# A change to a kernel

A Trainium2 kernel in Tile for eight cores. Each change is traced through the code before it is run; then its result is given, and at the end why.

## The inputs

From the reference program:

~~~python
D_MODEL = 1024
BATCH = 1
SEQ = 1024
DEPTH = 1
CTX_LEN = 256
GRID_W = 64
D_RNN = 1024
N_LRU_BLOCKS = 16
LRU_BLOCK = D_RNN // N_LRU_BLOCKS
CONV_W = 4
LRU_C = 8.0
N_HEADS = 16
HEAD_DIM = 64
D_NA = N_HEADS * HEAD_DIM
WIN_R = 8
WIN_C = 16
QBLK_C = 16
KBLK_C = 32
ROPE_BASE = 10000.0
N_EXPERTS = 16
D_EXPERT = 2048
EC_CAPACITY = 2
IN_SIZES = (D_RNN, D_RNN, D_NA, D_NA, D_NA, D_MODEL, D_MODEL)
N_IN = sum(IN_SIZES)
EPS = 1e-6
NEG_INF = -1e30
kernel_name = 'hybrid_rglru_natten_ecmoe_dit_layer'
_drawn_inputs = setup_float32
def setup_float32(seed: int = 0) -> dict:
    key = jax.random.key(0)
    ks = jax.random.split(key, 24)
    f32 = jnp.float32
    def nrm(k, shape, fan_in):
        return jax.random.normal(k, shape, f32) * (fan_in ** -0.5)
    def small(k, shape):
        return 0.02 * jax.random.normal(k, shape, f32)
    u = jax.random.uniform(ks[14], (DEPTH, 2, D_RNN), f32, minval=0.9, maxval=0.999)
    p = u ** (1.0 / LRU_C)
    lam = jnp.log(p) - jnp.log1p(-p)
    return {
        'x': jax.random.normal(ks[0], (BATCH, SEQ, D_MODEL), f32),
        'c': jax.random.normal(ks[1], (BATCH, D_MODEL), f32),
        'ctx': jax.random.normal(ks[2], (BATCH, CTX_LEN, D_MODEL), f32),
        'c_ctx': jax.random.normal(ks[3], (D_MODEL,), f32),
        'w_mod': nrm(ks[4], (DEPTH, D_MODEL, 6 * D_MODEL), D_MODEL),
        'b_mod': small(ks[5], (DEPTH, 6 * D_MODEL)),
        'w_in': nrm(ks[6], (DEPTH, D_MODEL, N_IN), D_MODEL),
        'b_in': small(ks[7], (DEPTH, N_IN)),
        'conv_w': nrm(ks[8], (DEPTH, CONV_W, D_RNN), CONV_W),
        'conv_b': small(ks[9], (DEPTH, D_RNN)),
        'lru_wa': nrm(ks[10], (DEPTH, 2, N_LRU_BLOCKS, LRU_BLOCK, LRU_BLOCK), LRU_BLOCK),
        'lru_ba': small(ks[11], (DEPTH, 2, D_RNN)),
        'lru_wi': nrm(ks[12], (DEPTH, 2, N_LRU_BLOCKS, LRU_BLOCK, LRU_BLOCK), LRU_BLOCK),
        'lru_bi': small(ks[13], (DEPTH, 2, D_RNN)),
        'lru_lambda': lam,
        'na_rpb': 0.1 * jax.random.normal(ks[15], (DEPTH, N_HEADS, 2 * WIN_R - 1, 2 * WIN_C - 1), f32),
        'w_proj_rnn': nrm(ks[16], (DEPTH, D_RNN, D_MODEL), D_RNN),
        'w_proj_na': nrm(ks[17], (DEPTH, D_NA, D_MODEL), D_NA),
        'w_out': nrm(ks[18], (DEPTH, D_MODEL, D_MODEL), D_MODEL),
        'w_router': nrm(ks[19], (DEPTH, D_MODEL, N_EXPERTS), D_MODEL),
        'w_exp_gate': nrm(ks[20], (DEPTH, N_EXPERTS, D_MODEL, D_EXPERT), D_MODEL),
        'w_exp_up': nrm(ks[21], (DEPTH, N_EXPERTS, D_MODEL, D_EXPERT), D_MODEL),
        'w_exp_down': nrm(ks[22], (DEPTH, N_EXPERTS, D_EXPERT, D_MODEL), D_EXPERT),
        'final_norm': 1.0 + small(ks[23], (D_MODEL,)),
    }
def setup_float32(seed=0):
    import zlib
    import numpy as np
    out = dict(_drawn_inputs(seed))
    spreads = {}
    factors = {'lru_ba': 22.211, 'lru_bi': 8.0, 'na_rpb': 23.407, 'final_norm': 8.725}
    for name, (base, spread) in spreads.items():
        noise = np.random.default_rng([zlib.crc32(name.encode()), seed]).standard_normal(out[name].shape)
        drawn = base * np.exp(spread * noise) if base else spread * noise
        out[name] = __import__('jax').numpy.asarray(drawn.astype(out[name].dtype))
    for name, factor in factors.items():
        out[name] = (out[name] * factor).astype(out[name].dtype)
    return out
def setup_inputs():
    return {k: jnp.asarray(v).astype(jnp.bfloat16) for k, v in setup_float32(0).items()}
~~~

## The kernel

This version passes the check below. Parts that the changes do not touch are left out, as marked.

~~~python
from contextlib import ExitStack
import ml_dtypes
import numpy as np
import concourse.bass as bass
from concourse import mybir
from concourse.libnrt import PhysicalAddress, get_dma_mask_from_physical, logical_to_physical_core_id
from concourse.kernels.custom_comms.mesh import (
    tile_mesh_allgather_device,
    tile_mesh_alltoall_device,
)
F32 = mybir.dt.float32
BF16 = mybir.dt.bfloat16
AF = mybir.ActivationFunctionType
ALU = mybir.AluOpType
AX = mybir.AxisListType
GROUPS = [list(range(8))]
KS = (0, 8, 24, 32)
TY = (0, 1, 1, 2)
ALL3 = ("core_a", "core_b", "hbm")
def input_shard_spec():
    return {
        "conv_w": (None, None, ALL3),
# ... lines 23 to 74 left out
def kernel(tc, ins, outs):
    nc = tc.nc
    V, S, G, T, SP = nc.vector, nc.scalar, nc.gpsimd, nc.tensor, nc.sync
# ... lines 78 to 84 left out
    rpb_d = nc.dram_tensor("rpb_pad", [1, 1088], BF16)
    tw_d = nc.dram_tensor("tw_scr", [16, 3 * 38 * 32], BF16)
    xg_d = nc.dram_tensor("xg_scr", [1024, 1024], BF16)
    def mms(out_ap, pairs):
        n = len(pairs)
        for i, (l, r) in enumerate(pairs):
            T.matmul(out_ap, lhsT=l, rhs=r, start=(i == 0), stop=(i == n - 1))
    with (
# ... lines 93 to 96 left out
    ):
        def psS(name="psS"):
            return PS.tile([128, 2, 512], F32, name=name, tag="S", bufs=2)
        def psM(shape, dt=F32, name="psM"):
            return PS.tile(shape, dt, name=name, tag="mm", bufs=3)
        def ps1(shape, dt=F32, name="ps1"):
            return PS.tile(shape, dt, name=name, tag="sm", bufs=1)
        def flat(ap):
            return ap.rearrange("p a b -> p (a b)")
        cnt = [0]
        def at(kb, shape, dt=BF16, name="t", bufs=None):
            cnt[0] += 1
            kw = {} if bufs is None else {"bufs": bufs, "tag": name}
            nm = f"{name}_{cnt[0]}" if bufs is None else name
            return M.tile(shape, dt, name=nm, offset=int(kb * 1024), **kw)
        SLOTS = [8 * i for i in range(8)] + [98 + 8 * i for i in range(5)] + [64 + 8 * i for i in range(4)]
        def warm(n):
            pw_ = ps1([128, 384], name="warm")
            for _ in range(n):
                T.matmul(pw_[:], lhsT=ident, rhs=cst[:], start=True, stop=True)
        def slot(i):
            return at(SLOTS[i], [128, 8, 512], name="w")
        cst = K.tile([128, 384], BF16, name="cst")
# ... lines 120 to 122 left out
        prm = K.tile([128, 24], F32, name="prm")
        prm2 = K.tile([128, 6], F32, name="prm2")
        mod1 = K.tile([128, 8, 4], F32, name="mod1")
        mod2 = K.tile([128, 8, 4], F32, name="mod2")
        yrT = K.tile([128, 8, 128], BF16, name="yrT")
        ynT = K.tile([128, 8, 128], BF16, name="ynT")
        sgT = K.tile([128, 8, 256], BF16, name="sgT")
        wrt = K.tile([128, 8, 16], BF16, name="wrt")
        ones = K.tile([128, 128], BF16, name="ones")
        V.memset(ones[:], 1.0)
        if True:
            prmb = K.tile([128, 24], BF16, name="prmb")
            prmm = K.tile([128, 6], BF16, name="prmm")
            ccb = K.tile([128, 8, 2], BF16, name="ccb")
            win = at(84, [128, 8, 7, 128], name="win")
            JC = {0: (0, 0), 2: (0, 1), 4: (0, 2), 6: (0, 3), 7: (0, 4), 1: (1, 0), 3: (1, 1), 5: (1, 2)}
# ... lines 139 to 141 left out
            def xT(j, c0, n):
                return xTg[:, c0 // 128:(c0 + n) // 128, j, :]
            def cT(j, c0, n):
                return cTt[JC[j][0]][:, JC[j][1], c0:c0 + n]
# ... lines 146 to 148 left out
            wmv = ins["w_mod"][0].rearrange("(p j) (s n) -> p j s n", j=8, s=6)
            SP.dma_start(out=ccb[:, :, 0], in_=ins["c"][0].rearrange("(p j) -> p j", j=8))
            S.dma_start(out=ccb[:, :, 1], in_=ins["c_ctx"][:].rearrange("(p j) -> p j", j=8))
            S.dma_start(
# ... lines 153 to 156 left out
            V.memset(lw[:], 0.0)
            zrow = at(157.5, [1, 1088], name="zrow")
            tw = at(159.75, [16, 3, 38, 32], name="tw")
            V.memset(zrow[:], 0.0)
            V.memset(tw[:, :, 0:4, :], 0.0)
            V.memset(tw[:, :, 34:38, :], 0.0)
            qz = [at(180 + 2 * h, [128, 2, 4, 8, 16], name=f"qz{h}") for h in range(2)]
            V.memset(qz[0][64:128], 0.0)
            V.memset(qz[1][0:64], 0.0)
            epst = K.tile([128, 1], F32, name="epst")
            V.memset(epst[:], 1e-6)
            def xload(i):
                src = ins["x"][0, i * 128:(i + 1) * 128, :] if i < 8 else ins["ctx"][0, (i - 8) * 128:(i - 7) * 128, :]
                SP.dma_start(out=xraw[i][:], in_=src)
            xo = at(122, [128, 1024], name="xo")
            SP.dma_start(out=xo[:], in_=ins["x"][0, bass.ds(pid * 128, 128), :])
            for s in range(2):
                SP.dma_start(out=wm[:, :, s, :], in_=wmv[:, :, s, bass.ds(pid * 128, 128)])
            SP.dma_start(out=cst[:], in_=cst_d[:])
            SP.dma_start(out=zrow[:, 64:64 + 930], in_=ins["na_rpb"][0].rearrange("(o h) r c -> o (h r c)", o=1))
            winv = ins["w_in"][0].rearrange("(j p) (s n) -> p j s n", p=128, s=7)
            def wload(s):
                SP.dma_start(out=win[:, :, s, :], in_=winv[:, :, s, bass.ds(pid * 128, 128)])
            wload(1)
            xload(8)
# ... lines 182 to 190 left out
            cth = K.tile([128, 16], F32, name="cth")
            ccf = ccb[:].rearrange("p j v -> p (j v)")
            S.activation(out=cth[:], in_=ccf, func=AF.Tanh, scale=0.5)
            sqd = K.tile([128, 1], F32, name="sqd")
            S.activation(out=sqd[:], in_=epst[:], func=AF.Sqrt)
            V.scalar_tensor_tensor(out=cth[:], in0=cth[:], scalar=1.0, in1=ccf, op0=ALU.add, op1=ALU.mult)
            cs = K.tile([128, 8, 2], BF16, name="cs")
# ... lines 198 to 200 left out
            ss = K.tile([128, 10], F32, name="ss")
            rs = K.tile([128, 10], F32, name="rs")
            sd = K.tile([128, 10], F32, name="sd")
            def stat(src, i, eng):
                junk = at(118 + 2 * (i % 2), [128, 1024], name=f"junk{i % 2}", bufs=1)
                if eng is S:
                    S.activation(out=junk[:], in_=src[:], func=AF.Square, accum_out=ss[:, i:i + 1])
                else:
                    V.tensor_tensor_reduce(
                        out=junk[:], in0=src[:], in1=src[:], scale=1.0, scalar=0.0,
                        op0=ALU.mult, op1=ALU.add, accum_out=ss[:, i:i + 1],
                    )
            pm = ps1([128, 4], name="pm")
            mine1 = K.tile([128, 4], F32, name="mine1")
# ... lines 215 to 228 left out
            wload(3)
            SP.dma_start(out=rpb_d[:], in_=zrow[:])
            JJ = {0: 0, 2: 0, 4: 0, 6: 0, 7: 0, 1: 1, 3: 1, 5: 1}
            def mod_ev(dst, src, j, v):
                if JJ[j] == 0:
                    V.tensor_scalar(out=dst, in0=src, scalar1=mod1[:, j, 2 + v:3 + v], scalar2=mod1[:, j, v:v + 1], op0=ALU.mult, op1=ALU.add)
                else:
                    S.activation(out=dst, in_=src, func=AF.Identity, scale=mod1[:, j, 2 + v:3 + v], bias=mod1[:, j, v:v + 1])
            stat(xraw[8], 8, S)
            for j in range(8):
                V.tensor_scalar(out=xTo[:, j, :], in0=pto_[:, j, :], scalar1=mod1[:, j, 2:3], scalar2=mod1[:, j, 0:1], op0=ALU.mult, op1=ALU.add)
            tile_mesh_allgather_device(tc, xTg[:].rearrange("p r j t -> p r (j t)"), flat(xTo[:]), "R p f -> S p R f", replica_groups=GROUPS)
            for g in range(2):
                ps_ = slice(64 * g, 64 * g + 64)
                SP.dma_start(out=lw[ps_, 0:2, 64 * g:64 * g + 64], in_=ins["lru_wa"][0, :, g].rearrange("d i j -> i d j"))
                SP.dma_start(out=lw[ps_, 2:4, 64 * g:64 * g + 64], in_=ins["lru_wi"][0, :, g].rearrange("d i j -> i d j"))
            trig = at(138, [128, 2048], name="trig")
            G.tensor_copy(out=trig[0:1, 0:1], in_=xTo[0:1, 0, 0:1])
            SP.dma_start(out=trig[:], in_=trig_d[:])
            for ty in range(3):
                src = bass.AP(rpb_d, 64 + (0, -8, -16)[ty], [[1, 16], [31, 30], [1, 32]])
                SP.dma_start(out=tw[:, ty, 4:34, :], in_=src)
            for s in range(2, 6):
                SP.dma_start(out=wmB[:, :, s - 2, :], in_=wmv[:, :, s, bass.ds(pid * 128, 128)])
            wload(2)
            wload(4)
            SP.dma_start(out=tw_d[:], in_=tw[:].rearrange("p t h k -> p (t h k)"))
            maskt = at(153, [128, 2, 3, 384], name="maskt")
            SP.dma_start(out=maskt[:].rearrange("p a b c -> p (a b c)"), in_=mask_d[:])
            bias = at(144, [128, 2, 6, 384], name="bias")
            for half in range(2):
                for ty in range(3):
                    off = 1216 * ty + 32 * (4 if half == 0 else 0)
                    for h in range(2):
                        src = bass.AP(tw_d, off + 480 * h, [[32, 8], [3648, 16], [1, 384]])
                        SP.dma_start(out=bias[:, half, 2 * ty + h, :], in_=src)
                    if half * 3 + ty in (0, 2, 4):
                        wload({0: 0, 2: 5, 4: 6}[half * 3 + ty])
            wt = {}
            def wtloads(tok):
                for nm in ("w_proj_rnn", "w_proj_na", "w_out"):
                    for hh in range(2):
                        wt[nm, hh] = slot(len(wt))
                        G.tensor_copy(out=wt[nm, hh][0:1, 0, 0:1], in_=tok)
                        SP.dma_start(out=wt[nm, hh][:], in_=ins[nm][0].rearrange("(j p) n -> p j n", p=128)[:, :, 512 * hh:512 * hh + 512])
                SP.dma_start(out=wrt[:], in_=ins["w_router"][0].rearrange("(j p) e -> p j e", p=128))
                loadc(0, 2)
            echunks = {}
            def eload(key, t_):
                e, part, a, b = key
                if part == "d":
                    src = ins["w_exp_down"][0, e].rearrange("(k p) d -> p k d", p=128)[:, 8 * b:8 * b + 8, 512 * a:512 * a + 512]
                else:
                    nm = "w_exp_gate" if part == "g" else "w_exp_up"
                    src = ins[nm][0, e].rearrange("(j p) f -> p j f", p=128)[:, :, 512 * a:512 * a + 512]
                SP.dma_start(out=t_[:], in_=src)
                echunks[key] = t_
            order = []
# ... lines 287 to 291 left out
            CSLOT = [6, 7] + list(range(8, 17)) + list(range(0, 6)) + [6, 7] + list(range(8, 13))
            def loadc(lo, hi, tok=None):
                for n in range(lo, hi):
                    t_ = slot(CSLOT[n])
                    if tok is not None:
                        G.tensor_copy(out=t_[0:1, 0, 0:1], in_=tok)
                    eload(order[n], t_)
# ... lines 299 to 304 left out
            for k in range(2):
# ... lines 306 to 309 left out
                for q_ in range(4):
                    j = 4 * k + q_
                    mod_ev(cT(j, 0, 256), flat(pt[:, q_]), j, 1)
            warm(8)
            def zmm(ps_ap, s, src, c0, n):
                o = ps_ap.rearrange("p (a b) -> p a b", b=128) if src is xT else ps_ap
                mms(o, [(win[:, j, s, :], src(j, c0, n)) for j in range(8)])
            hb = K.tile([128, 4], F32, name="hb")
            sp4 = K.tile([128, 2], F32, name="sp4")
            nsp4 = K.tile([128, 2], F32, name="nsp4")
            bq = K.tile([128, 1], F32, name="bq")
# ... lines 321 to 335 left out
            vcT = at(175, [128, 256], name="vcT")
            yna = at(191, [128, 8, 128], name="yna")
            ynr = flat(yna[:]).rearrange("p (r c) -> p r c", c=64)
            kTr = kT[:].rearrange("p (r c) -> p r c", c=64)
            sg = at(187, [128, 8, 256], name="sg")
            hbg = K.tile([128, 2], F32, name="hbg")
            V.tensor_scalar(out=hbg[:], in0=prm[:, 5:7], scalar1=0.5, scalar2=None, op0=ALU.mult)
            yrnn = at(193, [128, 8, 128], name="yrnn")
            gts = {}
            def zev(s, src, c0, n, dst, scale=None, bias_=None, act=False):
                p = psM([128, n], name="pz")
                zmm(p[:], s, src, c0, n)
                if s == 1 or act:
                    kw = {} if scale is None else {"scale": scale}
                    S.activation(out=dst, in_=p[:], func=AF.Identity, bias=prm[:, s:s + 1] if bias_ is None else bias_, **kw)
                elif scale is None:
                    V.tensor_scalar(out=dst, in0=p[:], scalar1=prm[:, s:s + 1], scalar2=None, op0=ALU.add)
                else:
                    V.tensor_scalar(out=dst, in0=p[:], scalar1=prm[:, s:s + 1], scalar2=scale, op0=ALU.add, op1=ALU.mult)
            def qk_a(which, c):
                nat = at(167, [128, 512], name="nat", bufs=2)
                if which == 0:
                    zev(2, xT, 512 * c, 512, nat[:], 0.125, bq[:], act=True)
                else:
                    zev(3, xT, 512 * c, 512, nat[:])
                return nat
            def qk_b(which, c, nat):
# ... lines 363 to 365 left out
                p2 = psM([128, 512], name="prot")
                T.matmul(p2[:], lhsT=rotm, rhs=nat[:], start=True, stop=True)
                V.tensor_tensor(out=m1[:], in0=nat[:], in1=trig[:, cs_], op=ALU.mult)
                V.tensor_tensor(out=m2[:], in0=p2[:], in1=trig[:, 1024 + 512 * c:1536 + 512 * c], op=ALU.mult)
# ... lines 370 to 378 left out
            def conv(src, s0, d0, n):
                p = psM([128, n], name="pconv")
                mms(p[:], [(dg[:, k, :], src[:, s0 + k:s0 + k + n]) for k in range(4)])
                V.tensor_scalar(out=xc[:, d0:d0 + n], in0=p[:], scalar1=prm[:, 11:12], scalar2=None, op0=ALU.add)
            def lgate(gi, d):
                g_ = at((110, 105)[gi], [128, 1280], F32 if gi == 0 else BF16, name=f"gt{gi}", bufs=2)
                p = psS("pgate")
                p2 = psM([128, 256], name="pgate2")
                for c in range(2):
                    T.matmul(p[:, c, :], lhsT=lw[:, gi * 2 + d, :], rhs=xc[:, 256 * d + 512 * c:256 * d + 512 * c + 512], start=True, stop=True)
                T.matmul(p2[:], lhsT=lw[:, gi * 2 + d, :], rhs=xc[:, 256 * d + 1024:256 * d + 1280], start=True, stop=True)
                S.activation(out=g_[:, 0:1024], in_=flat(p[:]), func=AF.Tanh, scale=0.5, bias=hb[:, gi * 2 + d:gi * 2 + d + 1])
                S.activation(out=g_[:, 1024:1280], in_=p2[:], func=AF.Tanh, scale=0.5, bias=hb[:, gi * 2 + d:gi * 2 + d + 1])
                gts[d, gi] = g_
            def coef(d):
                a_ = at(120, [128, 1280], F32, name="a_", bufs=2)
                th = at(130, [128, 1280], name="th", bufs=2)
                S.activation(out=a_[:], in_=gts[d, 0][:], func=AF.Exp, scale=nsp4[:, d:d + 1], bias=nsp4[:, d:d + 1])
                S.activation(out=th[:], in_=gts[d, 0][:], func=AF.Tanh, scale=sp4[:, d:d + 1], bias=sp4[:, d:d + 1])
                G.tensor_tensor(out=gts[d, 0][:], in0=a_[:], in1=a_[:], op=ALU.mult)
                gts[d, 2], gts[d, 3] = a_, th
            def igate(d):
                V.scalar_tensor_tensor(out=gts[d, 1][:], in0=gts[d, 1][:], scalar=1.0, in1=xc[:, 256 * d:256 * d + 1280], op0=ALU.add, op1=ALU.mult)
# ... lines 402 to 411 left out
            def maskadd(half, tys=(0, 1, 2)):
                for ty in tys:
                    (G if half == 0 else V).tensor_tensor(
                        out=bias[:, half, ty * 2:ty * 2 + 2, :], in0=bias[:, half, ty * 2:ty * 2 + 2, :],
                        in1=maskt[:, half, ty:ty + 1, :].broadcast_to([128, 2, 384]), op=ALU.add,
                    )
# ... lines 418 to 420 left out
            mine2 = K.tile([128, 4], F32, name="mine2")
# ... lines 422 to 465 left out
            def scan(d, lo=0, hi=1280):
                a_, th, o = gts[d, 2], gts[d, 3], gts[d, 0]
                if d == 0:
                    sl_, ini = slice(lo, hi), o[:, lo - 1:lo]
                else:
                    sl_ = slice(1279 - lo, None if hi == 1280 else 1279 - hi, -1)
                    ini = o[:, 1280 - lo:1281 - lo] if lo else None
                V.tensor_tensor_scan(out=o[:, sl_], data0=a_[:, sl_], data1=th[:, sl_], initial=ini if lo else 0.0, op0=ALU.mult, op1=ALU.add)
# ... lines 474 to 494 left out
            def gate_step(n):
                for _ in range(n):
# ... lines 497 to 503 left out
                    if j == 7:
# ... lines 505 to 509 left out
                        )
            def yrnn_out():
                hs = gts[0, 2]
                G.tensor_tensor(out=hs[:, 0:1024], in0=gts[0, 0][:, 256:1280], in1=gts[1, 0][:, 0:1024], op=ALU.add)
                G.tensor_tensor(out=flat(yrnn[:]), in0=hs[:, 0:1024], in1=ygl[:], op=ALU.mult)
                tile_mesh_alltoall_device(tc, yrT[:], yrnn[:], replica_groups=GROUPS)
            st = {}
            def stA(it):
# ... lines 518 to 521 left out
                sc = psS("sc")
                T.matmul(sc[:, 0, 0:320], lhsT=qv, rhs=kv[:, 0:10, :], start=True, stop=False)
                T.matmul(sc[:, 1, 64:320], lhsT=qv, rhs=kcT[:], start=True, stop=True)
                T.matmul(sc[:, 1, 0:64], lhsT=qv, rhs=kv[:, 10:12, :], start=True, stop=False)
                T.matmul(sc[:, 0, 0:320], lhsT=ident, rhs=bt[:, 0:320], start=False, stop=True)
                T.matmul(sc[:, 1, 0:64], lhsT=ident, rhs=bt[:, 320:384], start=False, stop=True)
                nm = K.tile([128, 1], F32, name="nm", tag="nm", bufs=4)
                V.tensor_reduce(out=nm[:], in_=sc[:, :, 0:320], axis=AX.XY, op=ALU.max, negate=True)
                st[it] = [sc, nm, None]
            def stE(it):
                sc, nm, _ = st[it]
                P = at(158, [128, 640], name="P", bufs=3)
                sm = K.tile([128, 1], F32, name="sm", tag="sm", bufs=4)
                S.activation(out=P[:].rearrange("p (a b) -> p a b", a=2), in_=sc[:, :, 0:320], func=AF.Exp, bias=nm[:], accum_out=sm[:])
                st[it] = [P, sm, None]
            def stB(it):
                P, sm, _ = st[it]
                pt = psM([128, 640], BF16, name="ptp")
                for b in range(5):
                    T.transpose(pt[:, 128 * b:128 * b + 128], P[:, 128 * b:128 * b + 128], ident)
                PT = at(161.75, [128, 640], name="PT", bufs=3)
                if it % 4 == 0 or (it >= 7 and it % 2 == 0):
                    V.tensor_copy(out=PT[:], in_=pt[:])
                else:
                    S.copy(out=PT[:], in_=pt[:])
                st[it][2] = PT
            def stC(it):
                half, j, h = it // 8, (it // 2) % 4, it % 2
                _, sm, PT = st[it]
                ri = K.tile([128, 1], F32, name="ri", tag="ri", bufs=4)
# ... lines 552 to 562 left out
            def stD(it):
                half, j = it // 8, (it // 2) % 4
                if True:
                    pt = psM([128, 128], BF16, name="pto")
                    T.transpose(pt[:], st["osb", it // 2][:], ident)
                    V.tensor_copy(out=ynr[:, 8 * half:8 * half + 8, 16 * j:16 * j + 16], in_=pt[:].rearrange("p (r c) -> p r c", c=16)[:, ::-1, ::-1])
            g1b = at(167, [128, 1024], name="g1b")
            g2b = at(169, [128, 1024], name="g2b")
            mod2b = K.tile([128, 8, 4], BF16, name="mod2b")
            wrs = K.tile([128, 8, 16], BF16, name="wrs")
            brt = K.tile([128, 16], F32, name="brt")
            def gbc(dst, s, hh):
                pb = psM([128, 512], name="pb")
                for r in range(4):
                    T.matmul(pb[:, 128 * r:128 * r + 128], lhsT=mod2b[:, 4 * hh + r, s:s + 1].broadcast_to([128, 128]), rhs=ident, start=True, stop=True)
                S.copy(out=dst[:, 512 * hh:512 * hh + 512], in_=pb[:])
            def router_prep():
                V.tensor_copy(out=mod2b[:], in_=mod2[:])
                for j in range(8):
                    V.tensor_scalar(out=wrs[:, j, :], in0=wrt[:, j, :], scalar1=mod2[:, j, 2:3], scalar2=None, op0=ALU.mult)
                pbr = psM([128, 16], name="pbr")
                mms(pbr[:], [(mod2b[:, j, 1:2].broadcast_to([128, 128]), wrt[:, j, :]) for j in range(8)])
                V.tensor_copy(out=brt[:], in_=pbr[:])
            pas = []
            def proj_rnn(mh):
                if mh == 0:
                    pas.append(psS("pa"))
                for m in range(4):
                    mms(pas[0][:, mh, 128 * m:128 * m + 128], [(wt["w_proj_rnn", mh][:, k, 128 * m:128 * m + 128], yrT[:, k, :]) for k in range(8)])
            def proj_rnn_out():
                pa = pas.pop()
                for mh in range(2):
                    ta = at(171 + 2 * mh, [128, 512], F32, name="ta")
                    V.tensor_tensor(out=ta[:].rearrange("p (a b) -> p a b", b=128), in0=pa[:, mh].rearrange("p (a b) -> p a b", b=128), in1=sgT[:, 4 * mh:4 * mh + 4, 0:128], op=ALU.mult)
                    pas.append(ta)
            extra = {
                1: lambda: scan(1, 0, 320), 2: lambda: scan(1, 320, 640), 3: lambda: scan(1, 640, 960), 4: lambda: scan(1, 960, 1280),
                6: lambda: (yrnn_out(), loadc(2, 6, yrnn[0:1, 0, 0:1])),
                16: lambda: tile_mesh_alltoall_device(tc, sgT[:], sg[:], replica_groups=GROUPS),
            }
            gsteps = [2] * 16
            for it in range(24):
                if 4 <= it <= 19:
                    stC(it - 4)
                if 1 <= it <= 16:
                    stE(it - 1)
                if 2 <= it <= 17:
# ... lines 610 to 616 left out
                if it in extra:
                    extra[it]()
            tile_mesh_alltoall_device(tc, ynT[:], yna[:], replica_groups=GROUPS)
            proj_rnn(0)
            proj_rnn(1)
            router_prep()
            proj_rnn_out()
        if True:
            xown = at(138, [128, 1024], BF16, name="xown")
            fnb = at(140, [128, 1024], BF16, name="fnb")
            identf = at(142, [128, 1153], F32, name="identf")
            iota_t = identf[:, 128:1152]
            iota_p = identf[:, 1152:1153]
            G.tensor_copy(out=xown[0:1, 0:1], in_=yna[0:1, 0, 0:1])
            SP.dma_start(out=xown[:], in_=ins["x"][0, bass.ds(pid * 128, 128), :])
            SP.dma_start(out=identf[:], in_=identf_d[:])
            loadc(6, 11, yna[0:1, 0, 0:1])
            mixT = at(147, [128, 8, 128], name="mixT")
            for mh in range(2):
                pn = psM([128, 512], name="pn")
                for m in range(4):
                    mms(pn[:, 128 * m:128 * m + 128], [(wt["w_proj_na", mh][:, k, 128 * m:128 * m + 128], ynT[:, k, :]) for k in range(8)])
                tn = at(175, [128, 512], F32, name="f5", bufs=2)
                V.tensor_tensor(out=tn[:].rearrange("p (a b) -> p a b", b=128), in0=pn[:].rearrange("p (a b) -> p a b", b=128), in1=sgT[:, 4 * mh:4 * mh + 4, 128:256], op=ALU.mult)
                V.tensor_tensor(out=flat(mixT[:, 4 * mh:4 * mh + 4, :]), in0=pas[mh][:], in1=tn[:], op=ALU.add)
            gbc(g1b, 0, 0)
            gbc(g1b, 0, 1)
            x1 = at(155, [128, 1024], F32, name="x1")
            sq = K.tile([128, 4], F32, name="sq")
            pw = K.tile([128, 1], F32, name="pw")
            V.memset(pw[:], -0.5)
            sqn = K.tile([128, 5], F32, name="sqn")
# ... lines 649 to 653 left out
            def xpose(qd):
                hh = qd // 2
                if qd % 2 == 0:
                    ptx[hh] = psS("ptx")[:].rearrange("p a b -> p (a b)").bitcast(BF16)
                for j in (2 * qd, 2 * qd + 1):
                    T.transpose(ptx[hh][:, 128 * (j % 4):128 * (j % 4) + 128], xb[:, 128 * j:128 * j + 128], ident)
                if qd == 1:
                    S.copy(out=flat(xhT[:, 0:4, :]), in_=ptx[0][:, 0:512])
            for qd in range(4):
                c_ = slice(256 * qd, 256 * qd + 256)
                po = psM([128, 256], name="pout")
                mms(po[:], [(mixT[:, k, :], wt["w_out", qd // 2][:, k, 256 * (qd % 2):256 * (qd % 2) + 256]) for k in range(8)])
                V.tensor_tensor(out=x1[:, c_], in0=po[:], in1=g1b[:, c_], op=ALU.mult)
                V.tensor_tensor(out=xb[:, c_], in0=x1[:, c_], in1=xown[:, c_], op=ALU.add)
                junk = at(195, [128, 256], name="junk2")
                S.activation(out=junk[:], in_=xb[:, c_], func=AF.Square, scale=1.0 / 32, accum_out=sqn[:, qd:qd + 1])
                if qd >= 2:
                    xpose(qd - 2)
            xpose(2)
            xpose(3)
            V.tensor_copy(out=flat(xhT[:, 4:8, :]), in_=ptx[1][:, 0:512])
            V.tensor_reduce(out=sq[:, 0:1], in_=sqn[:], axis=AX.X, op=ALU.add)
            r2 = K.tile([128, 1], F32, name="n2rs")
            G.tensor_tensor(out=r2[:], in0=sq[:, 0:1], in1=pw[:], op=ALU.pow)
            pl = ps1([128, 16], name="pl")
            mms(pl[:], [(xhT[:, j, :], wrs[:, j, :]) for j in range(8)])
            lg = K.tile([128, 16], F32, name="lg")
            V.scalar_tensor_tensor(out=lg[:], in0=pl[:], scalar=r2[:], in1=brt[:], op0=ALU.mult, op1=ALU.add)
            lm = K.tile([128, 1], F32, name="lm")
            V.tensor_reduce(out=lm[:], in_=lg[:], axis=AX.X, op=ALU.max, negate=True)
            ex = K.tile([128, 16], F32, name="ex")
            es = K.tile([128, 1], F32, name="es")
# ... lines 686 to 689 left out
            er = K.tile([128, 1], F32, name="er")
            V.reciprocal(out=er[:], in_=es[:])
            aff = K.tile([128, 8, 2], F32, name="aff")
            V.tensor_scalar(out=flat(aff[:]), in0=ex[:], scalar1=er[:], scalar2=1e-30, op0=ALU.mult, op1=ALU.max)
            affi = flat(aff[:]).bitcast(mybir.dt.int32)
            V.tensor_scalar(out=affi, in0=affi, scalar1=-2, scalar2=None, op0=ALU.bitwise_and)
            af = K.tile([128, 8, 2], F32, name="af")
            V.tensor_scalar(out=xh[:], in0=xb[:], scalar1=r2[:], scalar2=None, op0=ALU.mult)
            tile_mesh_alltoall_device(tc, af[:], aff[:], replica_groups=GROUPS)
            tile_mesh_allgather_device(tc, xg_d[:].rearrange("(r p) f -> r p f", p=128), xh[:], "R p f -> S R p f", replica_groups=GROUPS)
            V.tensor_tensor(out=x1[:], in0=x1[:], in1=xown[:], op=ALU.add)
            loadc(11, 12, af[0:1, 0, 0:1])
            xeT = [[at(159 + 2 * e + hf, [128, 4, 128], name=f"xeT{e}{hf}") for hf in range(2)] for e in range(2)]
            gcol = K.tile([128, 2], F32, name="gcol")
            GT = at(163, [128, 2, 1024], name="GT")
            mo3 = at(64, [128, 8, 256], name="mo3")
            idxf = K.tile([128, 2, 2], F32, name="idxf")
            idxu = [K.tile([128, 1], mybir.dt.uint32, name=f"idxu{e}") for e in range(2)]
            ye = at(171, [128, 2, 1024], name="ye")
            PC = ((256, 256), (512, 256), (768, 256), (0, 256))
            sc_d = [nc.dram_tensor(f"moe_sc{i}", [1024, n], BF16) for i, (_, n) in enumerate(PC[:3])]
            rcv = [at(o, [128, 8, n], name="rcv") for o, (c0, n) in zip((0, 4, 8, 12), PC)]
            abt, rkt = {}, {}
            cq = {}
            def bcast(e):
                ab = at((181, 151)[e], [128, 1024], F32, name="abc")
                for hh in range(2):
                    pb = psM([128, 512], name="pabc")
                    for r in range(4):
                        T.matmul(pb[:, 128 * r:128 * r + 128], lhsT=af[:, 4 * hh + r, e:e + 1].broadcast_to([128, 128]), rhs=identf[:, 0:128], start=True, stop=True)
                    S.copy(out=ab[:, 512 * hh:512 * hh + 512], in_=pb[:])
                abt[e] = ab
            def diag_eq(e, Qa, lo=0):
                for i in range(lo, 8):
                    G.tensor_scalar(out=Qa[:, i, :], in0=abt[e][:, 128 * i:128 * i + 128], scalar1=af[:, i, e:e + 1], scalar2=None, op0=ALU.is_equal)
                G.tensor_tensor(out=Qa[:, lo:, :], in0=Qa[:, lo:, :], in1=tri3.broadcast_to([128, 8 - lo, 128]), op=ALU.mult)
            tri3 = cst[:, 256:384].rearrange("p (o c) -> p o c", o=1)
            near = K.tile([128, 2, 8], F32, name="near")
            hfs = K.tile([128, 128], BF16, name="hfs")
            iop0 = K.tile([128, 1], F32, name="iop0")
            def rank_first():
                ab = abt[0]
                C = {i: at(o, [128, 1024], name=f"C{i}") for i, o in ((7, 191), (6, 189), (5, 151), (4, 153))}
                Qa = at(193, [128, 8, 128], name="Qa0")
                Qb = at(195, [128, 3, 128], name="Qb0")
                def sign(i, lo, hi):
                    for a_, b_, k in ((lo, min(hi, 128 * (i + 1)), 0), (max(lo, 128 * (i + 1)), hi, 1)):
                        if a_ < b_:
                            S.activation(out=C[i][:, a_:b_], in_=ab[:, a_:b_], func=AF.Sign, scale=-1.0, bias=near[:, k, i:i + 1])
                sign(7, 0, 1024)
                sign(6, 0, 1024)
                sign(4, 0, 512)
                sign(5, 0, 1024)
                diag_eq(0, Qa, 3)
                def cv(i):
                    C[i] = at(185, [128, 1024], name="C", bufs=2)
                    V.tensor_scalar(out=C[i][:, 128 * (i + 1):], in0=ab[:, 128 * (i + 1):], scalar1=af[:, i, 0:1], scalar2=None, op0=ALU.is_le)
                    V.tensor_scalar(out=C[i][:, 0:128 * (i + 1)], in0=ab[:, 0:128 * (i + 1)], scalar1=af[:, i, 0:1], scalar2=None, op0=ALU.is_lt)
                rk = psS("rank")
                rkt[0] = rk
                def cm(i, w=ones, halves=(0, 1), stop=False):
                    for hh in halves:
                        T.matmul(rk[:, hh, :], lhsT=w[:], rhs=C[i][:, 512 * hh:512 * hh + 512], start=(i == 0), stop=stop)
                def qm(i):
                    T.matmul(flat(rk[:])[:, 128 * i:128 * i + 128], lhsT=ones[:], rhs=(Qb if i < 3 else Qa)[:, i, :], start=False, stop=False)
                for i in range(4):
                    cv(i)
                    cm(i)
                    if i == 1:
                        cm(7, hfs)
                cm(6, hfs)
                for i in range(3):
                    V.scalar_tensor_tensor(out=Qb[:, i, :], in0=ab[:, 128 * i:128 * i + 128], scalar=af[:, i, 0:1], in1=tri, op0=ALU.is_equal, op1=ALU.mult)
                V.tensor_scalar(out=C[4][:, 640:], in0=ab[:, 640:], scalar1=af[:, 4, 0:1], scalar2=0.5, op0=ALU.is_le, op1=ALU.subtract)
                V.tensor_scalar(out=C[4][:, 512:640], in0=ab[:, 512:640], scalar1=af[:, 4, 0:1], scalar2=0.5, op0=ALU.is_lt, op1=ALU.subtract)
                for i in range(8):
                    qm(i)
                cm(4, hfs, (0,))
                cm(4, ones, (1,))
                cm(5, hfs, (0,), stop=True)
                cm(5, hfs, (1,), stop=True)
            iop = (iop0[:], iota_p)
            def rank_second_v(i):
                ab = abt[1]
                if i == 0:
                    cq["a"] = at(185, [128, 1024], name="Ca")
                    cq["q"] = at(187, [128, 8, 128], name="Qa1")
                    diag_eq(1, cq["q"])
                acc = cq["a"]
                a_i = af[:, i, 1:2]
                if i == 0:
                    V.tensor_scalar(out=acc[:, 128:], in0=ab[:, 128:], scalar1=a_i, scalar2=None, op0=ALU.is_le)
                    V.tensor_scalar(out=acc[:, 0:128], in0=ab[:, 0:128], scalar1=a_i, scalar2=None, op0=ALU.is_lt)
                else:
                    if i < 7:
                        s_ = slice(128 * (i + 1), 1024)
                        V.scalar_tensor_tensor(out=acc[:, s_], in0=ab[:, s_], scalar=a_i, in1=acc[:, s_], op0=ALU.is_le, op1=ALU.add)
                    s_ = slice(0, 128 * (i + 1))
                    V.scalar_tensor_tensor(out=acc[:, s_], in0=ab[:, s_], scalar=a_i, in1=acc[:, s_], op0=ALU.is_lt, op1=ALU.add)
            def rank_second_mm():
                rk = psS("rank")
                rkt[1] = rk
                for hh in range(2):
                    s_ = slice(512 * hh, 512 * hh + 512)
                    T.matmul(rk[:, hh, :], lhsT=ones[:], rhs=cq["a"][:, s_], start=True, stop=False)
                    T.matmul(rk[:, hh, :], lhsT=ones[:], rhs=flat(cq["q"][:])[:, s_], start=False, stop=True)
            def pick(e):
                ab, rk = abt[e], rkt[e]
                dum = at(189, [128, 1024], name="dum")
                for hh in range(2):
                    s_ = slice(512 * hh, 512 * hh + 512)
                    V.scalar_tensor_tensor(out=dum[:, s_], in0=rk[:, hh, :], scalar=iop[e], in1=iota_t[:, s_], op0=ALU.is_equal, op1=ALU.mult, accum_out=idxf[:, e, hh:hh + 1])
                V.tensor_tensor(out=idxu[e][:], in0=idxf[:, e, 0:1], in1=idxf[:, e, 1:2], op=ALU.add)
                xe = at(192, [128, 1024], name="xe")
                G.indirect_dma_start(xe[:], None, xg_d[:], bass.IndirectOffsetOnAxis(ap=idxu[e][:], axis=0))
                return xe
            def gates_of(e):
                V.scalar_tensor_tensor(out=GT[:, e], in0=flat(rkt[e][:]), scalar=iop[e], in1=abt[e][:], op0=ALU.is_equal, op1=ALU.mult, accum_out=gcol[:, e:e + 1])
            def dispatch(e, xe):
                for hf in range(2):
                    pt = psM([128, 4, 128], BF16, name="ptxe")
                    for j in range(4):
                        T.transpose(pt[:, j, :], xe[:, 512 * hf + 128 * j:512 * hf + 128 * j + 128], ident)
                    for j in range(4):
                        jj = 4 * hf + j
                        if hf == 0:
                            V.tensor_scalar(out=xeT[e][hf][:, j, :], in0=pt[:, j, :], scalar1=mod2[:, jj, 2:3], scalar2=mod2[:, jj, 1:2], op0=ALU.mult, op1=ALU.add)
                        else:
                            S.activation(out=xeT[e][hf][:, j, :], in_=pt[:, j, :], func=AF.Identity, scale=mod2[:, jj, 2:3], bias=mod2[:, jj, 1:2])
            def ffn(e, q_, hid, mid=None):
                wg, wu = echunks[e, "g", q_, 0], echunks[e, "u", q_, 0]
                if q_ == 0:
                    pgu = psS("pgu")
                    pg, pu = pgu[:, 0, :], pgu[:, 1, :]
                    for n, j in enumerate((0, 4, 1, 5, 2, 6, 3, 7)):
                        for (pp, w) in ((pg, wg), (pu, wu)):
                            for f in range(4):
# ... lines 827 to 836 left out
                S.activation(out=sl[:], in_=pg, func=AF.Silu)
                V.tensor_tensor(out=flat(hid[:, 4 * q_:4 * q_ + 4, :]), in0=pu, in1=sl[:], op=ALU.mult)
            def down(e, c0, n, hid):
                pd = psM([128, n], name="pd") if e == 0 else psS("pd")[:, 0, 0:n]
                hh, o = c0 // 512, c0 % 512
                mms(pd[:, 0:n], [(hid[:, k, :], echunks[e, "d", hh, k // 8][:, k % 8, o:o + n]) for k in range(16)])
                b = min(max(c0, 256), c0 + n)
                if c0 < b:
                    V.tensor_tensor(out=ye[:, e, c0:b], in0=pd[:, 0:b - c0], in1=g2b[:, c0:b], op=ALU.mult)
                if b < c0 + n:
                    V.scalar_tensor_tensor(out=ye[:, e, b:c0 + n], in0=pd[:, b - c0:n], scalar=gcol[:, e:e + 1], in1=g2b[:, b:c0 + n], op0=ALU.mult, op1=ALU.mult)
            def scatter(e, dq):
                c0, n = PC[dq]
                kw = {"compute_op": ALU.add} if e else {}
                G.indirect_dma_start(sc_d[dq][:], bass.IndirectOffsetOnAxis(ap=idxu[e][:], axis=0), ye[:, e, c0:c0 + n], None, **kw)
            def combine(h):
                for i in range(0, 8, 4):
                    pc = psM([128, 512], name="pc")
                    for b in range(4):
                        mms(pc[:, 128 * b:128 * b + 128], [(GT[:, e, 128 * (i + b):128 * (i + b) + 128], ye[:, e, 128 * h:128 * h + 128]) for e in range(2)])
                    S.copy(out=mo3[:, i:i + 4, 128 * h:128 * h + 128], in_=pc[:].rearrange("p (a b) -> p a b", b=128))
            bcast(0)
            V.memset(hfs[:], 0.5)
            V.tensor_scalar(out=iop0[:], in0=iota_p, scalar1=-256.0, scalar2=None, op0=ALU.add)
            for k, c in ((0, -1.25 * 2.0**-24), (1, 1.25 * 2.0**-24)):
                V.scalar_tensor_tensor(out=near[:, k, :], in0=af[:, :, 0], scalar=c, in1=af[:, :, 0], op0=ALU.mult, op1=ALU.add)
            rank_first()
            bcast(1)
            xe0 = pick(0)
            warm(12)
            gates_of(0)
            loadc(12, 17, xe0[0:1, 0:1])
            SP.dma_start(out=fnb[:], in_=ins["final_norm"][:].partition_broadcast(128))
            zero = at(194, [128, 256], name="zero")
            V.memset(zero[:], 0.0)
            for i, (_, n) in enumerate(PC[:3]):
                SP.dma_start(out=sc_d[i][:].rearrange("(s p) n -> p s n", p=128), in_=zero[:, 0:n].rearrange("p (o n) -> p o n", o=1).broadcast_to([128, 8, n]))
            dispatch(0, xe0)
            hid = at(147, [128, 16, 128], name="hid")
            for q_ in range(4):
                ffn(0, q_, hid)
                for i in range(3 * q_, min(8, 3 * q_ + 3)):
                    rank_second_v(i)
                if q_ == 3:
                    rank_second_mm()
                    xe1 = pick(1)
                    gates_of(1)
                    loadc(17, 24, xe1[0:1, 0:1])
            down(0, 0, 512, hid)
            down(0, 512, 512, hid)
            for dq in range(3):
                scatter(0, dq)
            dispatch(1, xe1)
            hid = at(147, [128, 16, 128], name="hid")
            x1h = at(151, [128, 1024], name="x1h")
            x1l = at(153, [128, 1024], name="x1l")
            for q_ in range(4):
# ... lines 894 to 902 left out
            sq3 = K.tile([128, 4], F32, name="sq3")
            junk = at(185, [128, 384], name="junk3")
            S.activation(out=sq3[:, 0:1], in_=pw[:], func=AF.Sqrt, scale=-1.0)
            V.memset(sq3[:, 3:4], 1e-6)
            def finish_piece(dq, part):
                c0, n = PC[dq]
                V.tensor_tensor(out=ybd[:, c0:c0 + n], in0=part, in1=fnb[:, c0:c0 + n], op=ALU.mult)
                S.activation(out=junk[:, 0:n], in_=part, func=AF.Square, scale=1.0 / 32, accum_out=sq3[:, dq:dq + 1])
            def summed(i):
                c0, n = PC[i]
                ps = psS("psum")[:, 0, 0:n]
                mms(ps, [(ident, t_[:, c0:c0 + n]) for t_ in (x1h, x1l)] + [(ident, rcv[i][:, s, :]) for s in range(8)])
                return ps
            with tc.collective(replica_groups=GROUPS, shared_outs=[*(t_[:] for t_ in rcv), fall[:]], sems=20, stream="tail") as cc:
                def a2a(i):
                    if i < 3:
                        inc = cc.remote_dma_broadcast_einops(rcv[i][:], sc_d[i][:], remote_sem=cc.sems[i], local_sem=cc.sems[8 + i], rearrange="R (S p) n -> S p R n")
                    else:
                        inc = cc.remote_dma_broadcast_einops(rcv[i][:], mo3[:], remote_sem=cc.sems[i], local_sem=cc.sems[8 + i], rearrange="R p S n -> S p R n")
                    cc.wait_inc(cc.sems[i], inc, acquire=[rcv[i][:]])
                LAST = 7
                def sem_of(sem, rank):
                    return sem if sem != LAST or rank == 1 else 10 + rank
                def to_rank0(ops, sent):
                    for arm in tc.SwitchCoreId([mybir.EngineType.Pool], n=128):
# ... lines 928 to 948 left out
                        if rank != 0 and sent == 19:
                            for slot_, cols in ((18, [(258, 514), (514, 770)]), (19, [op[1:] for op in ops])):
                                cc.wait_inc(
                                    cc.sems[slot_], 2 * masks[rank].bit_count(), block_collective=True,
                                    acquire_for_writing=[yb[:, lo:hi] for lo, hi in cols],
                                )
                for dq in range(4):
# ... lines 956 to 958 left out
                    else:
                        down(1, *PC[dq], hid)
                    if dq < 3:
                        scatter(1, dq)
# ... lines 963 to 975 left out
                ps = summed(3)
                S.activation(out=junk[:, 0:256], in_=ps, func=AF.Square, scale=1.0 / 32, accum_out=sq[:, 0:1])
                S.activation(out=sq[:, 3:4], in_=sq[:, 0:1], func=AF.Sqrt, bias=sq[:, 2:3])
                V.tensor_tensor(out=ybd[:, 0:256], in0=ps, in1=fnb[:, 0:256], op=ALU.mult)
                V.reciprocal(out=r3, in_=sq[:, 3:4])
                to_rank0([(6, 770, 1026), (LAST, 0, 258)], 19)
                for i in range(4):
                    cc.wait_inc(
                        cc.sems[8 + i], nc.gpsimd.remote_dma_broadcast_local_sem_inc, block_collective=True,
                        acquire_for_writing=[mo3[:] if i == 3 else sc_d[i][:]],
                    )
# ... lines 987 to 996 left out
~~~

## The check

Each version is built for the chip and then run in the instruction-level simulator with its race detector on. The run must end, and the outputs must be finite and agree with the reference within bounds. A version can fail by a data race, a semaphore race, a deadlock, NaN or inf, wrong values, a read of memory that it has not written, or a refusal by the build. The simulator fills memory that was never written with NaN and refuses most reads of bytes that still belong to an earlier tile. Tile gives a tile its slot at its first write; tiles of one tag take their slots in the order in which the code first writes them, while other ready work may be reordered; a deadlock over slots is found when the kernel is built.

## Change 1, to the kernel above

~~~diff
--- before.py
+++ after.py
@@ -163,6 +163,10 @@
             qz = [at(180 + 2 * h, [128, 2, 4, 8, 16], name=f"qz{h}") for h in range(2)]
             V.memset(qz[0][64:128], 0.0)
             V.memset(qz[1][0:64], 0.0)
+            PC = ((256, 256), (512, 256), (768, 256), (0, 256))
+            sc_d = [nc.dram_tensor(f"moe_sc{i}", [1024, n], BF16) for i, (_, n) in enumerate(PC[:3])]
+            zero = K.tile([128, 256], BF16, name="zero")
+            G.memset(zero[:], 0.0)
             epst = K.tile([128, 1], F32, name="epst")
             V.memset(epst[:], 1e-6)
             def xload(i):
@@ -273,6 +277,8 @@
                         SP.dma_start(out=wt[nm, hh][:], in_=ins[nm][0].rearrange("(j p) n -> p j n", p=128)[:, :, 512 * hh:512 * hh + 512])
                 SP.dma_start(out=wrt[:], in_=ins["w_router"][0].rearrange("(j p) e -> p j e", p=128))
                 loadc(0, 2)
+                for i, (_, n) in enumerate(PC[:3]):
+                    SP.dma_start(out=sc_d[i][:].rearrange("(s p) n -> p s n", p=128), in_=zero[:, 0:n].rearrange("p (o n) -> p o n", o=1).broadcast_to([128, 8, n]))
             echunks = {}
             def eload(key, t_):
                 e, part, a, b = key
@@ -597,7 +603,7 @@
                     pas.append(ta)
             extra = {
                 1: lambda: scan(1, 0, 320), 2: lambda: scan(1, 320, 640), 3: lambda: scan(1, 640, 960), 4: lambda: scan(1, 960, 1280),
-                6: lambda: (yrnn_out(), loadc(2, 6, yrnn[0:1, 0, 0:1])),
+                6: lambda: (yrnn_out(), loadc(2, 5, yrnn[0:1, 0, 0:1])),
                 16: lambda: tile_mesh_alltoall_device(tc, sgT[:], sg[:], replica_groups=GROUPS),
             }
             gsteps = [2] * 16
@@ -630,7 +636,7 @@
             G.tensor_copy(out=xown[0:1, 0:1], in_=yna[0:1, 0, 0:1])
             SP.dma_start(out=xown[:], in_=ins["x"][0, bass.ds(pid * 128, 128), :])
             SP.dma_start(out=identf[:], in_=identf_d[:])
-            loadc(6, 11, yna[0:1, 0, 0:1])
+            loadc(5, 9, yna[0:1, 0, 0:1])
             mixT = at(147, [128, 8, 128], name="mixT")
             for mh in range(2):
                 pn = psM([128, 512], name="pn")
@@ -698,7 +704,7 @@
             tile_mesh_alltoall_device(tc, af[:], aff[:], replica_groups=GROUPS)
             tile_mesh_allgather_device(tc, xg_d[:].rearrange("(r p) f -> r p f", p=128), xh[:], "R p f -> S R p f", replica_groups=GROUPS)
             V.tensor_tensor(out=x1[:], in0=x1[:], in1=xown[:], op=ALU.add)
-            loadc(11, 12, af[0:1, 0, 0:1])
+            loadc(9, 10, af[0:1, 0, 0:1])
             xeT = [[at(159 + 2 * e + hf, [128, 4, 128], name=f"xeT{e}{hf}") for hf in range(2)] for e in range(2)]
             gcol = K.tile([128, 2], F32, name="gcol")
             GT = at(163, [128, 2, 1024], name="GT")
@@ -706,8 +712,6 @@
             idxf = K.tile([128, 2, 2], F32, name="idxf")
             idxu = [K.tile([128, 1], mybir.dt.uint32, name=f"idxu{e}") for e in range(2)]
             ye = at(171, [128, 2, 1024], name="ye")
-            PC = ((256, 256), (512, 256), (768, 256), (0, 256))
-            sc_d = [nc.dram_tensor(f"moe_sc{i}", [1024, n], BF16) for i, (_, n) in enumerate(PC[:3])]
             rcv = [at(o, [128, 8, n], name="rcv") for o, (c0, n) in zip((0, 4, 8, 12), PC)]
             abt, rkt = {}, {}
             cq = {}
@@ -750,24 +754,28 @@
                 def cm(i, w=ones, halves=(0, 1), stop=False):
                     for hh in halves:
                         T.matmul(rk[:, hh, :], lhsT=w[:], rhs=C[i][:, 512 * hh:512 * hh + 512], start=(i == 0), stop=stop)
-                def qm(i):
-                    T.matmul(flat(rk[:])[:, 128 * i:128 * i + 128], lhsT=ones[:], rhs=(Qb if i < 3 else Qa)[:, i, :], start=False, stop=False)
-                for i in range(4):
-                    cv(i)
-                    cm(i)
-                    if i == 1:
-                        cm(7, hfs)
+                def qm(i, stop=False):
+                    T.matmul(flat(rk[:])[:, 128 * i:128 * i + 128], lhsT=ones[:], rhs=(Qb if i < 3 else Qa)[:, i, :], start=False, stop=stop)
+                cv(0)
+                cm(0)
+                cm(7, hfs)
+                cv(1)
+                cm(1)
                 cm(6, hfs)
+                cv(2)
+                cm(2)
+                cm(4, hfs, (0,))
+                cv(3)
+                cm(3)
+                cm(5, hfs, (0,))
                 for i in range(3):
                     V.scalar_tensor_tensor(out=Qb[:, i, :], in0=ab[:, 128 * i:128 * i + 128], scalar=af[:, i, 0:1], in1=tri, op0=ALU.is_equal, op1=ALU.mult)
                 V.tensor_scalar(out=C[4][:, 640:], in0=ab[:, 640:], scalar1=af[:, 4, 0:1], scalar2=0.5, op0=ALU.is_le, op1=ALU.subtract)
                 V.tensor_scalar(out=C[4][:, 512:640], in0=ab[:, 512:640], scalar1=af[:, 4, 0:1], scalar2=0.5, op0=ALU.is_lt, op1=ALU.subtract)
-                for i in range(8):
-                    qm(i)
-                cm(4, hfs, (0,))
-                cm(4, ones, (1,))
-                cm(5, hfs, (0,), stop=True)
-                cm(5, hfs, (1,), stop=True)
+                for i in (3, 4, 5, 6, 7, 0, 1, 2):
+                    qm(i, stop=(i == 2))
+                cm(5, hfs, (1,))
+                cm(4, ones, (1,), stop=True)
             iop = (iop0[:], iota_p)
             def rank_second_v(i):
                 ab = abt[1]
@@ -865,12 +873,8 @@
             xe0 = pick(0)
             warm(12)
             gates_of(0)
-            loadc(12, 17, xe0[0:1, 0:1])
+            loadc(10, 17, idxf[0:1, 0, 0:1])
             SP.dma_start(out=fnb[:], in_=ins["final_norm"][:].partition_broadcast(128))
-            zero = at(194, [128, 256], name="zero")
-            V.memset(zero[:], 0.0)
-            for i, (_, n) in enumerate(PC[:3]):
-                SP.dma_start(out=sc_d[i][:].rearrange("(s p) n -> p s n", p=128), in_=zero[:, 0:n].rearrange("p (o n) -> p o n", o=1).broadcast_to([128, 8, n]))
             dispatch(0, xe0)
             hid = at(147, [128, 16, 128], name="hid")
             for q_ in range(4):
@@ -881,7 +885,7 @@
                     rank_second_mm()
                     xe1 = pick(1)
                     gates_of(1)
-                    loadc(17, 24, xe1[0:1, 0:1])
+                    loadc(17, 24, idxf[0:1, 1, 0:1])
             down(0, 0, 512, hid)
             down(0, 512, 512, hid)
             for dq in range(3):
~~~

### Trace

1. The hunks, in order.
 - a) `PC` and `sc_d` move up. `zero` becomes a K tile [128,256] bf16 (512 B per partition), written by `G.memset`.
 - b) `wtloads` gains three SP DMAs of `zero` into `sc_d[0..2]`.
 - c) Iteration 6: `loadc(2,6)` becomes `loadc(2,5)`.
 - d) `loadc(6,11)` becomes `loadc(5,9)`.
 - e) `loadc(11,12)` becomes `loadc(9,10)`.
 - f) The later `PC`/`sc_d` definitions go.
 - g) `rank_first`: the matmuls into the two banks of `rk` are reordered and the stop flags move.
 - h) `loadc(12,17)` with token `xe0` becomes `loadc(10,17)` with token `idxf[0:1,0,0:1]`. The late `zero` tile at 194, its memset and its DMAs go.
 - i) `loadc(17,24)` takes token `idxf[0:1,1,0:1]`.

2. Names. `PC`, `sc_d` and `zero` are bound before `def wtloads`, in the same function. `scatter`, `down`, `rcv`, `finish_piece` and `a2a` run later and see the same values. `wtloads` also uses `loadc` and `slot`, as before; its call site is left out. No name is lost.

3. Who writes `zero` before the DMA reads it? `G.memset(zero[:], 0.0)` covers all 256 columns of 128 partitions, and each n in PC[:3] is 256, so `zero[:, 0:n]` is fully written. GpSimd may memset SBUF. The source view [128,8,256] with a repeated middle dim is the one used before; only the source of a DMA repeats, and the destination names each element once: 8 x 128 rows of 256.

4. Can a scatter reach `sc_d` before the zeros? The zero DMA comes earlier in the code than `scatter(0, dq)`, and both access the same DRAM tensor, so the write-after-write dependency orders them. `scatter(1, dq)` adds with `ALU.add` to rows that are zero or expert 0's. Rows chosen by neither expert stay zero until `a2a` sends them. No line between `wtloads` and `scatter(0)` writes `sc_d` in the printed code. Moving the zeroing earlier keeps this order.

5. Space. The old `zero` sat at M offset 194 and was free there; the new one is 512 B in K. The highest printed M end is `Qb0`: 195 KiB + 768 B = 200448 B. The Trainium skill gives about 208 KiB usable, 212992 B, which leaves 12544 B. The printed K tiles, unpadded, are about 11356 B: 8192 for `yrT`, `ynT` and `sgT`, 768 for `cst`, 768 for `ones`, `hfs` and `wrt`, 256 for `wrs`, and the small ones. With `zero` this is 11868 B. With every small tile rounded up to 32 B it is near 12320 B, and 12832 B with `zero`, which would be over. The pool declarations are in left-out lines and the exact rounding and limit are not shown, so the total cannot be formed. This remains an open build risk, not a finding.

6. Loads: is every chunk loaded once, and before its use? The ranges are now 0-2, 2-5, 5-9, 9-10, 10-17, 17-24, contiguous over 24. The first 12 belong to expert 0 if `order` is per expert (lines left out); in any case chunks 0..16 are all in `echunks` before `ffn(0,0)`, as before, since `loadc(10,17)` precedes `dispatch(0, xe0)`.

7. Slots under the shifted loads. n=5 is slot 11, 122 to 130 KiB. It was loaded with the `yrnn` token and is now loaded with the `yna` token. Older tenants there include `xo` and the two `a_` buffers (120 to 130); the last printed reader of `a_` is `yrnn_out` through `hs`, at iteration 6. No printed tile is first written in 122..130 between the two places. n=9 is slot 15 (80), n=10 is slot 16 (88): both moved later, over the old `win` bytes. n=11 is slot 0, formerly `wt["w_proj_rnn",0]`, read in `proj_rnn(0)`; later is only safer. n=16 is slot 5, `w_out` half 1, last read by the `pout` matmuls of qd 2 and 3, all before `rank_first`.

8. Does the earlier token remove a needed wait? `xe0` waited for the indirect DMA; `idxf` is written by the accumulators in `pick`. `G.tensor_copy(out=t_[0:1,0,0:1], in_=tok)` now casts fp32 to bf16, both [1,1] in SBUF. The token value is overwritten by the load. Protection of the old bytes comes from the releases of the former tile, not from the token. For `loadc(17,24)`, slots 6, 7, 8..12 held n=0..6; the `ffn(0, ...)` readers precede it in code, and the load has to wait for their release. Any expert-0 down chunk among them would block identically in the earlier version, whose range was the same.

9. Could the Pool or SP queue now wait in a circle? Pool issues the gather of `pick(0)`, then copies that need `idxf` and released slots 16 and 0..5, all long dead. `gates_of(0)` is on Vector. For the second batch, the copies wait for PE readers of `ffn(0)`, which wait for loads 0..7 already issued. The early zero DMAs on SP need only a Pool memset near the kernel's start. No cycle appears.

10. `rank_first`, contributions to bank 0 of `rk`: cm(0), cm(7), cm(1), cm(6), cm(2), cm(4,hfs), cm(3), cm(5,hfs), then qm 3, 0, 1, 2. Bank 1: cm(0), cm(7), cm(1), cm(6), cm(2), cm(3), qm 4..7, cm(5,hfs), cm(4,ones). Before, each bank had the same terms: i=0..3 with ones, 7, 6, 5 with half weights, 4 split, and its four diagonal blocks. Only the order changed. The sums are of integers and halves, far below 2^24, so the order is exact.

11. Is the bit-clearing matmul still first in each bank? `start=(i == 0)` holds only in `cm(0)`, now still the first call and over all 512 columns of both banks. Everything after adds. Nothing starts a second time.

12. Are the operands written at the moved reads? cm(4,hfs,(0,)) reads C4 columns 0..511, written by `sign(4, 0, 512)`; Vector's 512.. writes are disjoint and come later, before cm(4,ones,(1,)). C5 is whole from `sign(5, 0, 1024)`. Qb has three blocks for i<3; Qa blocks 3..7 come from `diag_eq(0, Qa, 3)`. The tag "C" has two buffers: cv(2) needs cm(0) done, which precedes anything that waits on it; cv(3) needs cm(1). PE may stall at cm(7) for Scalar, but Scalar needs only `ab` and `near`.

13. Stop flags: bank 1 ends with the whole-width cm(4,ones,(1,),stop=True). Bank 0 ends with qm(2), stop over columns 256..383 only; columns 0..255 and 384..511 get no stopping matmul. Does `pick(0)` then read an open group? The Trainium skill says `last_mm` acts as flag 0 with no observable effect, and that a synchronised read of a partial sum is allowed; Tile orders the Vector read after all writers of the tile. Values are therefore complete. A checker stricter than that is not shown.

14. Weighing. The changed sums are the same, the loads cover every chunk, and the zeros are ordered before the scatters by the same DRAM tensor. The riskiest new access is the read of bank 0 after a partial-width stop. The remaining doubts are 512 B of K space and a stop check. The forecast is a pass.

Verdict before the run: it passes the check (chance of passing: 77 in 100).

### Result

The version was refused by the build.

~~~text
n_bytes=32: bufs=1, kb=4.0
INFO     concourse:_compat.py:1108   offset=154624 bytes=4096 bufs=1 align_bytes=32: bufs=1, kb=4.0
INFO     concourse:_compat.py:1108   offset=150528 bytes=4096 bufs=1 align_bytes=32: bufs=1, kb=4.0
INFO     concourse:_compat.py:1108   offset=156672 bytes=4608 bufs=1 align_bytes=32: bufs=1, kb=4.5
INFO     concourse:_compat.py:1108   offset=145408 bytes=4640 bufs=1 align_bytes=32: bufs=1, kb=4.53125
INFO     concourse:_compat.py:1108   gt0: bufs=2, kb=5.0
INFO     concourse:_compat.py:1108   a_: bufs=2, kb=5.0
INFO     concourse:_compat.py:1108   offset=163584 bytes=7296 bufs=1 align_bytes=32: bufs=1, kb=7.125
INFO     concourse:_compat.py:1108   offset=57344 bytes=8192 bufs=1 align_bytes=32: bufs=1, kb=8.0
INFO     concourse:_compat.py:1108   offset=0 bytes=8192 bufs=1 align_bytes=32: bufs=1, kb=8.0
INFO     concourse:_compat.py:1108   offset=8192 bytes=8192 bufs=1 align_bytes=32: bufs=1, kb=8.0
=========================== short test summary info ============================
FAILED test.py::test_kernel
!!!!!!!!!!!!!!!!!!!!!!!!!! stopping after 1 failures !!!!!!!!!!!!!!!!!!!!!!!!!!!
1 failed in 17.59s
~~~

## Trying a fix

Step 5 named this risk. The output is cut above its error line; the surviving table (145408/4640 is `identf`, 156672/4608 `maskt`, 163584/7296 `tw`) lists M's tiles by size, likely an SBUF overflow report. The only growth is the 512 B K tile `zero`.

~~~diff
--- before.py
+++ after.py
@@ -166,6 +166,6 @@
             PC = ((256, 256), (512, 256), (768, 256), (0, 256))
             sc_d = [nc.dram_tensor(f"moe_sc{i}", [1024, n], BF16) for i, (_, n) in enumerate(PC[:3])]
-            zero = K.tile([128, 256], BF16, name="zero")
-            G.memset(zero[:], 0.0)
+            hfs = K.tile([128, 128], BF16, name="hfs")
+            G.memset(hfs[:], 0.0)
             epst = K.tile([128, 1], F32, name="epst")
             V.memset(epst[:], 1e-6)
@@ -278,6 +278,6 @@
                 SP.dma_start(out=wrt[:], in_=ins["w_router"][0].rearrange("(j p) e -> p j e", p=128))
                 loadc(0, 2)
-                for i, (_, n) in enumerate(PC[:3]):
-                    SP.dma_start(out=sc_d[i][:].rearrange("(s p) n -> p s n", p=128), in_=zero[:, 0:n].rearrange("p (o n) -> p o n", o=1).broadcast_to([128, 8, n]))
+                for i in range(3):
+                    SP.dma_start(out=sc_d[i][:].rearrange("(p s) (a n) -> p (s a) n", p=128, n=128), in_=hfs[:].rearrange("p (o n) -> p o n", o=1).broadcast_to([128, 16, 128]))
             echunks = {}
             def eload(key, t_):
@@ -730,5 +730,4 @@
             tri3 = cst[:, 256:384].rearrange("p (o c) -> p o c", o=1)
             near = K.tile([128, 2, 8], F32, name="near")
-            hfs = K.tile([128, 128], BF16, name="hfs")
             iop0 = K.tile([128, 1], F32, name="iop0")
             def rank_first():
~~~

K returns to its passing size: `hfs` already had 256 B there, holds zeros early, and its later memset to 0.5 waits for the three DMAs that read it. The view of 128 x 16 x 128 elements names all 1024 x 256 of each `sc_d` once. New risks are the merged `(s a)` view and the likely reading of the cut message; the reordered rank sums and moved loads could still hide a second fault. A pass is more likely than not. Chance of passing: 80 in 100.

The patched version passed the check.

The run confirms that the build accepts the kernel once K no longer holds the extra 512 B; no limit was printed, and the patched version was not run on a chip. The patch cures the shortage and keeps the early zeroing, the load ranges, the tokens and the rank order. It gives up the separate tile: `V.memset(hfs[:], 0.5)` now waits for three DMA reads. M's highest end is the other place to mend; in the printed code both `Qb0` and `junk2`, at 195 KiB, would have to move, since below `Qb0`'s end `junk2` still reaches 195.5 KiB and that frees only 256 B of the 288.

## Why change 1 failed

The deciding rule is that M's highest end plus K, each K tile rounded up to 32 B, must fit in the usable partition. It comes from the code's offsets and the Trainium skill's approximate figure of 208 KiB. By step 5's padded sum the change is 288 B over. The first kernel built because its `zero` lay at a fixed offset, ending at 194.5 KiB, below `Qb0`'s end.

On a chip. The build refuses this version, so no program exists and nothing reaches a chip.

The trace in hindsight. Step 5 had the answer and dropped it: "near 12320 B, and 12832 B with `zero`, which would be over", then "the total cannot be formed. This remains an open build risk, not a finding".

What it assumed was that the left-out pool lines leave the question open. Unprinted tiles, had there been any, could only raise the sum. The passing kernel bounds them too: under the same limit its spare room was at most 12544 - 12320 = 224 B, less than the 512 added. Only the rounding and the approximate limit were uncertain. Unrounded, the printed tiles fit at 11868, so the printed code shows the overflow only with the padding, which the listing supports: it gives `align_bytes=32` and 4640 bytes for the 4612 of `identf`.

Step 14 then reduced the shortage to "512 B of K space" as a doubt, called the read of bank 0 the riskiest point instead, and forecast a pass. Step 13's partial-width stop is no fault under this check: the patched version keeps it and passes.

To carry over. When a tile moves from a fixed-offset pool into a stacked one, check whether its old place set the fixed pool's top, and add up the other pool with each tile rounded to 32 B. A passing predecessor bounds the unprinted tiles: growth larger than its greatest possible spare room does not fit.
